# A change to a kernel

A Trainium2 kernel in Tile. Each change is traced through the code before it is run; then its result is given, and at the end why.

## The inputs

From the reference program:

~~~python
D_MODEL = 2048
BATCH = 1
SEQ = 256
DEPTH = 1
FOX_HEADS = 8
FOX_HD = 128
FOX_WIDTH = FOX_HEADS * FOX_HD
Q_BLOCK = 128
MLSTM_HEADS = 4
MLSTM_DQK = 128
MLSTM_DV = 256
MLSTM_QK_WIDTH = MLSTM_HEADS * MLSTM_DQK
MLSTM_V_WIDTH = MLSTM_HEADS * MLSTM_DV
MLSTM_CHUNK = 64
D_FF = 5632
CONV_W = 3
EPS = 1e-6
OFF_FQ = 0
OFF_FK = OFF_FQ + FOX_WIDTH
OFF_FV = OFF_FK + FOX_WIDTH
OFF_FF = OFF_FV + FOX_WIDTH
OFF_MQ = OFF_FF + FOX_HEADS
OFF_MK = OFF_MQ + MLSTM_QK_WIDTH
OFF_MV = OFF_MK + MLSTM_QK_WIDTH
OFF_MO = OFF_MV + MLSTM_V_WIDTH
OFF_MI = OFF_MO + MLSTM_V_WIDTH
OFF_MF = OFF_MI + MLSTM_HEADS
OFF_GA = OFF_MF + MLSTM_HEADS
OFF_GM = OFF_GA + D_MODEL
D_IN = OFF_GM + D_MODEL
kernel_name = "hybrid_fox_mlstm_convffn"
_drawn_inputs = setup_inputs
def setup_inputs(seed: int = 0) -> dict:
    key = jax.random.key(seed)
    ks = jax.random.split(key, 20)
    nrm = lambda k, shape, s: jax.random.normal(k, shape, jnp.float32) * s
    L = DEPTH
    return {
        "x": nrm(ks[0], (BATCH, SEQ, D_MODEL), 1.0),
        "norm1_g": 1.0 + nrm(ks[1], (L, D_MODEL), 0.1),
        "w_in": nrm(ks[2], (L, D_MODEL, D_IN), D_MODEL ** -0.5),
        "fox_f_bias": jnp.linspace(1.0, 4.0, FOX_HEADS, dtype=jnp.float32)[None] + nrm(ks[3], (L, FOX_HEADS), 0.1),
        "q_norm_g": 1.0 + nrm(ks[4], (L, FOX_HD), 0.1),
        "k_norm_g": 1.0 + nrm(ks[5], (L, FOX_HD), 0.1),
        "m_i_bias": nrm(ks[6], (L, MLSTM_HEADS), 0.1),
        "m_f_bias": jnp.linspace(3.0, 6.0, MLSTM_HEADS, dtype=jnp.float32)[None] + nrm(ks[7], (L, MLSTM_HEADS), 0.1),
        "m_norm_g": 1.0 + nrm(ks[8], (L, MLSTM_HEADS, MLSTM_DV), 0.1),
        "w_proj_a": nrm(ks[9], (L, FOX_WIDTH, D_MODEL), FOX_WIDTH ** -0.5),
        "w_proj_m": nrm(ks[10], (L, MLSTM_V_WIDTH, D_MODEL), MLSTM_V_WIDTH ** -0.5),
        "w_out": nrm(ks[11], (L, D_MODEL, D_MODEL), D_MODEL ** -0.5),
        "norm2_g": 1.0 + nrm(ks[12], (L, D_MODEL), 0.1),
        "w_up": nrm(ks[13], (L, D_MODEL, 2 * D_FF), D_MODEL ** -0.5),
        "conv_w": nrm(ks[14], (L, CONV_W, 2 * D_FF), CONV_W ** -0.5),
        "conv_b": nrm(ks[15], (L, 2 * D_FF), 0.02),
        "w_down": nrm(ks[16], (L, D_FF, D_MODEL), D_FF ** -0.5),
    }
def setup_inputs(seed=0):
    import zlib
    import numpy as np
    out = dict(_drawn_inputs(seed))
    spreads = {}
    factors = {'q_norm_g': 3.284, 'k_norm_g': 2.945, 'm_i_bias': 200.0, 'conv_b': 4.05}
    for name, (base, spread) in spreads.items():
        noise = np.random.default_rng([zlib.crc32(name.encode()), seed]).standard_normal(out[name].shape)
        drawn = base * np.exp(spread * noise) if base else spread * noise
        out[name] = __import__('jax').numpy.asarray(drawn.astype(out[name].dtype))
    for name, factor in factors.items():
        out[name] = (out[name] * factor).astype(out[name].dtype)
    return out
~~~

## The kernel

This version passes the check below.

~~~python
from contextlib import ExitStack, nullcontext
import numpy as np
import concourse.bass as bass
import concourse.tile as tile
from concourse import mybir
from concourse._compat import with_exitstack
from concourse.masks import make_causal_mask, make_identity, make_upper_triangular
F32 = mybir.dt.float32
F32R = mybir.dt.float32r
BF16 = mybir.dt.bfloat16
AF = mybir.ActivationFunctionType
ALU = mybir.AluOpType
AX = mybir.AxisListType
P = 128
D = 2048
S = 256
KD = D // P
FH, FD = 8, 128
MH, MDK, MDV = 4, 128, 256
FOXW = FH * FD
MW = MH * MDV
DFF = 5632
NF = DFF // P
EPS = 1e-6
BIG = 1e30
NG = 16
MOG = (348, 346, 346)
PLAIN = "p" * 8
G_PAIRS = "pSpSpSpp"
WO_PAIRS = "pSpSpppp"
Y_PAIRS = "p" + "Sp" * 10 + "p"
N_S = Y_PAIRS.count("S")
C_G1, C_G2, C_QG, C_KG, C_MG, C_CONV = 0, 16, 32, 33, 34, 42
CST = C_CONV + 2 * NF * 4
class Lazy:
    def __init__(self, f):
        self.f = f
    def __getitem__(self, i):
        return self.f(i)
@with_exitstack
def trunk(ctx: ExitStack, tc: tile.TileContext, a):
    nc = tc.nc
    const = ctx.enter_context(tc.tile_pool(name="const", bufs=1))
    wpool = ctx.enter_context(tc.tile_pool(name="wpool", bufs=3))
    big = ctx.enter_context(tc.tile_pool(name="big", bufs=1))
    work = ctx.enter_context(tc.tile_pool(name="work", bufs=2))
    dram = ctx.enter_context(tc.tile_pool(name="dram", bufs=1, space=bass.MemoryType.DRAM))
    psacc = ctx.enter_context(tc.tile_pool(name="psacc", bufs=4, space=bass.MemoryType.PSUM))
    psaux = ctx.enter_context(tc.tile_pool(name="psaux", bufs=4, space=bass.MemoryType.PSUM))
    def acc_tile(name):
        return psacc.tile([P, 512], F32, tag="acc", name=name)
    def aux_tile(name):
        return psaux.tile([P, 512], F32, tag="aux", name=name)
    def a8(name, shape, dtype=F32):
        return big.tile([P, *shape], dtype, tag="a8", bufs=15, name=name)
    def scratch(name, shape, tag="w2k", bufs=4):
        return work.tile(shape, F32, tag=tag, bufs=bufs, name=name)
    def junk_tile(n):
        return work.tile([P, 512], BF16, tag="junk", bufs=1, name="junk")[:, :n]
    def small(name, shape, bufs=4):
        return work.tile(shape, F32, tag=f"s_{name}", bufs=bufs, name=name)
    chunks, subs_of = [], []
    def add_chunk(ap, n, pieces=("whole", "whole")):
        subs_of.extend((len(chunks), i, kind) for i, kind in enumerate(pieces))
        chunks.append((ap, n, ap.tensor.name))
    def add_b(ap, n):
        for i in range(ap.shape[0]):
            add_chunk(ap[i], 4 * n)
    for i in range(8):
        add_chunk(a["w_mog0"][i], 2 * (MOG[0] + MOG[1]))
    add_b(a["w_mog1"], MOG[2])
    def add_pairs(ap, patterns):
        for i, kind in enumerate("".join(patterns)):
            pieces = ("b", "b21", "t13", "t24") if kind == "S" else ("whole", "whole")
            add_chunk(ap[i], 2048, pieces)
    for name in ("w_fox", "w_mqk", "w_mv"):
        add_b(a[name], 512)
    add_pairs(a["w_g"], [PLAIN] + [G_PAIRS] * 3)
    add_b(a["w_p"], 512)
    add_pairs(a["w_out"], [WO_PAIRS] * 2)
    n = len(subs_of)
    add_b(a["w_up"], 512)
    subs_of[n + 1], subs_of[n + 2] = subs_of[n + 2], subs_of[n + 1]
    add_pairs(a["w_dn"], [Y_PAIRS] * 2)
    raws, subs, s_tiles, last_of = {}, {}, {"of": None}, {}
    n_chunk = len(chunks)
    def load_chunk(i, part=None):
        if i >= n_chunk or (i in raws and part != 1):
            return
        src, n, _ = chunks[i]
        if i not in raws:
            raws[i] = wpool.tile([P, 2048], F32, tag="raw", bufs=3, name=f"raw{i}")
        c = slice(0, n) if part is None else slice(part * n // 2, (part + 1) * n // 2)
        nc.sync.dma_start(raws[i][:, c], src[:, c])
    def split_sub(j):
        if j >= len(subs_of) or j in subs:
            return
        i, s, kind = subs_of[j]
        load_chunk(i)
        if j < KD:
            put(hT[j][:, 0, :], hT[j][:, 1, :], xT[j], cst[:, C_G1 + j : C_G1 + j + 1])
        n = 512 if kind == "b21" else chunks[i][1] // 2
        raw, sums = raws[i], s_tiles.get("sums")
        if kind == "whole":
            src = raw[:, s * n : (s + 1) * n]
        elif kind == "b":
            src = raw[:, 512:1536]
            if s_tiles["of"] != chunks[i][2]:
                s_tiles["of"] = chunks[i][2]
                s_tiles["sums"] = a8(f"sums{i}", [2048])
            sums = s_tiles["sums"]
            with tc.issue_after(last_of["up"].ins) if "up" in last_of else nullcontext():
                nc.vector.tensor_tensor(
                    sums[:, :1024].rearrange("p (i c) -> p i c", i=2),
                    raw[:, :512].unsqueeze(1).to_broadcast([P, 2, 512]),
                    src.rearrange("p (i c) -> p i c", i=2), ALU.subtract,
                )
        elif kind == "b21":
            src = raw[:, 1536:]
            nc.vector.tensor_tensor(sums[:, 1024:1536], raw[:, 1024:1536], sums[:, :512], ALU.subtract)
        elif kind == "t13":
            src = sums[:, :1024]
            nc.vector.tensor_tensor(sums[:, 1536:], raw[:, 1536:], sums[:, 1024:1536], ALU.subtract)
        else:
            src = sums[:, 1024:]
        wh = wpool.tile([P, 1024], F32R, tag="wh", bufs=3, name=f"wh{j}")
        wl = wpool.tile([P, 1024], F32R, tag="wl", bufs=3, name=f"wl{j}")
        nc.scalar.activation(wh[:, :n], src, AF.Copy)
        nc.vector.tensor_tensor(wl[:, :n], src, wh[:, :n].bitcast(F32), ALU.subtract)
        subs[j] = (wh[:, :n], wl[:, :n])
    state = {"sub": 0}
    def next_sub(ahead=2):
        j = state["sub"]
        state["sub"] = j + 1
        i = subs_of[j][0]
        for c in range(i, i + 3):
            load_chunk(c)
        for q in range(j, j + ahead):
            split_sub(q)
        return subs.pop(j)
    tasks = []
    def run_tasks(n):
        for _ in range(min(n, len(tasks))):
            tasks.pop(0)()
    def put(hi, lo, src, scale=None):
        if scale is None:
            nc.scalar.activation(hi, src, AF.Copy)
            return nc.vector.tensor_tensor(lo, src, hi.bitcast(F32), ALU.subtract)
        else:
            nc.scalar.activation(hi, src, AF.Copy, scale=scale)
            nc.vector.scalar_tensor_tensor(
                out=lo, in0=src, scalar=scale, in1=hi.bitcast(F32), op0=ALU.mult, op1=ALU.subtract
            )
    def operand(name, n=KD):
        ts = [a8(f"{name}{i}", [4, 2, S], F32R) for i in range((n + 3) // 4)]
        return [ts[k // 4][:, k % 4] for k in range(n)], [
            ts[m // 2][:, 2 * (m % 2) : 2 * (m % 2) + 2] for m in range(n // 2)
        ]
    def put_pair(pair, src):
        return put(pair[:, :, 0, :], pair[:, :, 1, :], src.rearrange("p (k s) -> p k s", k=2))
    def put_sums(src, dst, keep):
        a11, a21, a12, a22 = (src[:, i * P : (i + 1) * P] for i in range(4))
        n = 4 if keep else 3
        sv = scratch("sv", [P, n * P])
        s2, s3, s4 = (sv[:, i * P : (i + 1) * P] for i in range(3))
        s1 = sv[:, 3 * P :] if keep else a21
        nc.vector.tensor_tensor(s3, a21, a11, ALU.subtract)
        nc.vector.tensor_tensor(s1, a21, a22, ALU.add)
        nc.vector.tensor_tensor(s2, s1, a11, ALU.subtract)
        nc.vector.tensor_tensor(s4, a12, s2, ALU.subtract)
        put(dst[0], dst[1], sv)
    def mm(out, lhsT, rhs, start, stop):
        nc.tensor.matmul(out, lhsT, rhs, start=start, stop=stop)
    def product_b(outs, act, k, wh, wl, first, last):
        for tok in range(2):
            t = slice(tok * P, (tok + 1) * P)
            for o, w in zip(outs[tok], wh):
                mm(o, act[k][:, 1, t], w, first, False)
            for o, w in zip(outs[tok], wh):
                mm(o, act[k][:, 0, t], w, False, False)
            for o, w in zip(outs[tok], wl):
                mm(o, act[k][:, 0, t], w, False, last)
    def block_b(name, act, n_k, n, k0=0, per_chunk=1, pool=acc_tile):
        outs = [[pool(f"{name}_{tok}")[:, :n]] for tok in range(2)]
        for k in range(0, n_k, 2):
            wh, wl = next_sub()
            for q in range(2):
                ws = slice(q * n, (q + 1) * n)
                product_b(
                    outs, act, k0 + k + q, [wh[:, ws]], [wl[:, ws]],
                    k + q == 0, k + q == n_k - 1,
                )
            if k % 4 == 2:
                run_tasks(per_chunk)
        return [o[0] for o in outs]
    def products_a(z, act, ks, wh, wl, first, last):
        for q, k in enumerate(ks):
            ws = slice(q * P, (q + 1) * P)
            mm(z, wh[:, ws], act[k].rearrange("p l s -> p (l s)"), first and q == 0, False)
            mm(z[:, :S], wl[:, ws], act[k][:, 0, :], False, last and q == len(ks) - 1)
    def half_a(z, act, s, tasks_per_sub=1):
        wh, wl = next_sub()
        products_a(z, act, range(8 * s, 8 * s + 8), wh, wl, s == 0, s == 1)
        run_tasks(tasks_per_sub)
    def block_a(name, act, pool=acc_tile):
        z = pool(name)
        for s in range(2):
            half_a(z, act, s)
        return z
    def s_block(name, pairs, s_ops, pattern, pools, dst, add=True, per_piece=0):
        q = [[pools[0](f"{name}q{tok}{h}") for h in range(2)] for tok in range(2)]
        ps, late, left = {}, [], pattern.count("S")
        n_s = left
        def prod(out, x, w, c, first, last):
            wh, wl = w[0][:, c * 512 : (c + 1) * 512], w[1][:, c * 512 : (c + 1) * 512]
            mm(out, x[1], wh, first, False)
            mm(out, x[0], wh, False, False)
            mm(out, x[0], wl, False, last)
        def piece():
            w = next_sub(3)
            for _ in range(min(2, len(late))):
                late.pop(0)()
            run_tasks(per_piece)
            return w
        def tt(o, x, y):
            late.append(lambda: nc.vector.tensor_tensor(o, x, y, ALU.add))
        for m, kind in enumerate(pattern):
            def op(i, tok):
                t = slice(tok * P, (tok + 1) * P)
                return pairs[m][:, i, 0, t], pairs[m][:, i, 1, t]
            if kind == "p":
                last = m == len(pattern) - 1
                ws = [piece(), piece()] if last else []
                todo = (
                    [(i, tok, h) for h in range(2) for tok in range(2) for i in range(2)] if last
                    else [(i, tok, h) for i in range(2) for h in range(2) for tok in range(2)]
                )
                for i, tok, h in todo:
                    if i == len(ws):
                        ws.append(piece())
                    prod(q[tok][h], op(i, tok), ws[i], 1 - h, m == 0 and i == 0, last and i == 1)
                continue
            first, last = left == n_s, left == 1
            left -= 1
            s1, s2, s3, s4 = s_ops[m]
            w = piece()
            if first:
                ps = {i: pools[1](f"{name}p{i}") for i in (1, 5, 7, 6)}
            prod(ps[1], op(0, 0), w, 0, first, last)
            prod(q[0][1], s4, w, 1, False, False)
            prod(q[0][0], op(1, 0), piece(), 0, False, False)
            w = piece()
            prod(ps[5], s1, w, 0, first, last)
            prod(ps[7], s3, w, 1, first, last)
            w = piece()
            prod(ps[6], s2, w, 0, first, last)
            prod(q[1][0], op(1, 1), w, 1, False, False)
            if not last:
                continue
            c11, c12, c21, c22 = (dst(tok, h) for tok in range(2) for h in range(2))
            u2 = scratch("u2", [P, 512])
            if add:
                u3 = scratch("u3", [P, 512])
                late.append(lambda: nc.scalar.activation(u2, ps[1], AF.Copy))
                tt(c11, c11, ps[1])
                tt(u2, u2, ps[6])
                tt(u3, u2, ps[7])
                tt(u2, u2, ps[5])
                tt(c21, c21, u3)
                tt(u3, u3, ps[5])
                tt(c12, c12, u2)
                tt(c22, c22, u3)
            else:
                late.append(lambda: nc.scalar.activation(c11, ps[1], AF.Copy))
                tt(u2, c11, ps[6])
                tt(c21, u2, ps[7])
                tt(c12, u2, ps[5])
                tt(c22, c21, ps[5])
        for f in late:
            f()
        return q
    def halves_added(z):
        t = scratch("sum", [P, S], tag="u1k", bufs=5)
        nc.scalar.activation(t, z[:, S:], AF.Copy)
        nc.vector.tensor_tensor(t, t, z[:, :S], ALU.add)
        return t
    cst = const.tile([P, CST], F32, name="cst")
    rows = const.tile([P, NG], F32, name="rows")
    nc.scalar.dma_start(cst[:, :C_CONV], a["cst"][:, :C_CONV])
    xts = [a8(f"xT{i}", [8, S]) for i in range(2)]
    xT = [xts[k // 8][:, k % 8] for k in range(KD)]
    hT, hT_pairs = operand("hT")
    def load_first(i):
        nc.sync.dma_start(
            xts[i // 4][:, 2 * (i % 4) : 2 * (i % 4) + 2, :], a["xT"][:, 2 * i : 2 * i + 2, :]
        )
        load_chunk(i, 0)
        load_chunk(i, 1)
    for i in range(4):
        load_first(i)
    warm = scratch("warm", [P, 512]).bitcast(BF16)[:, :512]
    nc.vector.memset(warm, 0.0)
    ps_warm = aux_tile("ps_warm")
    for _ in range(9):
        nc.tensor.matmul(ps_warm, warm[:, :P], warm, start=True, stop=True)
    first = small("first", [P, 1], 1)
    nc.vector.memset(first, 0.0)
    nc.scalar.activation(first, first, AF.Square)
    ident = const.tile([P, P], F32, name="ident")
    identb = const.tile([P, P], BF16, name="identb")
    upper = const.tile([P, P], F32, name="upper")
    ones = const.tile([P, P], F32, name="ones")
    mhalf = const.tile([P, 8], F32, name="mhalf")
    mask_qk = const.tile([P, P], BF16, name="mask_qk")
    mask_st = const.tile([P, P], BF16, name="mask_st")
    sel = const.tile([3 * 32, FH, P], BF16, name="sel")
    nFT = const.tile([3 * 32, S], BF16, name="nFT")
    MT = const.tile([3 * 32, S], BF16, name="MT")
    def when_there(x):
        return nc.gpsimd.tensor_copy(mhalf[:, :1], x[:, :1].bitcast(F32))
    def make_constants():
        nc.gpsimd.memset(mhalf, -0.5)
        make_identity(nc, ident)
        nc.gpsimd.memset(ones, 1.0)
        make_upper_triangular(nc, upper)
        make_identity(nc, identb)
        make_causal_mask(nc, mask_qk, mask_val=-BIG)
        nc.gpsimd.memset(mask_st, 0.0)
        nc.gpsimd.affine_select(
            out=mask_st, in_=mask_st, compare_op=ALU.is_ge, fill=BIG, base=0, pattern=[[1, P]],
            channel_multiplier=-1,
        )
        nc.gpsimd.memset(MT, 0.0)
        nc.gpsimd.memset(sel, 0.0)
        for i in range(3):
            nc.gpsimd.affine_select(
                out=sel, in_=sel, compare_op=ALU.not_equal, fill=1.0, base=-32 * i,
                pattern=[[-1, FH], [0, P]], channel_multiplier=1,
            )
    def bf16_parts(parts, rest):
        for i, p in enumerate(parts):
            nc.vector.tensor_copy(p, rest)
            if i < 2:
                nc.vector.tensor_tensor(rest, rest, p, ALU.subtract)
    def rsqrt_mean(out, ss, n, tmp):
        nc.vector.tensor_scalar(tmp, ss, 1.0 / n, EPS, ALU.mult, ALU.add)
        nc.gpsimd.tensor_tensor(out, tmp, mhalf[:, : out.shape[1]], ALU.pow)
    rb = const.tile([P, S], F32, name="rb")
    r1, r2 = const.tile([P, 2], F32, name="r1"), const.tile([P, 2], F32, name="r2")
    def add_squares(ss, x):
        nc.scalar.activation(junk_tile(512), x, AF.Square, accum_out=ss)
    def norm(r, ss, n):
        t, v = small("ss", [P, 2], 1), small("v", [P, 2], 1)
        nc.vector.tensor_reduce(t, ss, AX.X, ALU.add)
        rsqrt_mean(r, t, n, v)
    def as_rows(r):
        dg = scratch("dg", [P, S], tag="u1k", bufs=5)
        for tok in range(2):
            nc.vector.tensor_scalar_mul(dg[:, tok * P : (tok + 1) * P], ident, r[:, tok : tok + 1])
        ps = aux_tile("ps_rb")
        mm(ps[:, :S], ones, dg, True, True)
        nc.scalar.activation(rb, ps[:, :S], AF.Copy)
    og = a8("og", [2, MW])
    g16 = const.tile([P, 2, NG], F32, name="g16")
    def gate_evac(z, n, at, c0):
        for tok in range(2):
            r = r1[:, tok : tok + 1]
            if c0:
                nc.vector.scalar_tensor_tensor(
                    out=g16[:, tok, :], in0=z[tok][:, :NG], scalar=r, in1=rows, op0=ALU.mult,
                    op1=ALU.add,
                )
            nc.scalar.activation(og[:, tok, at : at + n - c0], z[tok][:, c0:n], AF.Sigmoid, scale=r)
    xt = [a8(f"xt{tok}", [D]) for tok in range(2)]
    ss1 = const.tile([P, 2, 4], F32, name="ss1")
    z = [[acc_tile(f"mog{c}_{tok}")[:, :n] for c, n in enumerate(MOG[:2])] for tok in range(2)]
    for k in range(KD):
        wh, wl = next_sub()
        for i in range(4, 8) if k == 0 else ():
            load_first(i)
        cols = [slice(0, MOG[0]), slice(MOG[0], MOG[0] + MOG[1])]
        product_b(z, hT, k, [wh[:, c] for c in cols], [wl[:, c] for c in cols], k == 0, k == KD - 1)
        if k == 5:
            with tc.issue_after(when_there(hT[6][:, 1, :]).ins):
                for tok in range(2):
                    nc.gpsimd.dma_start(xt[tok], a["x"][tok * P : (tok + 1) * P, :])
                make_constants()
        if k >= KD // 2:
            tok, q = divmod(k - KD // 2, 4)
            add_squares(ss1[:, tok, q : q + 1], xt[tok][:, q * 512 : (q + 1) * 512])
    nc.gpsimd.dma_start(rows, a["rows"].partition_broadcast(P))
    nc.gpsimd.dma_start(cst[:, C_CONV:], a["cst"][:, C_CONV:])
    tasks.extend([lambda: norm(r1, ss1, D), lambda: as_rows(r1)])
    z2 = block_b("mog2", hT, KD, MOG[2], pool=aux_tile)
    gate_evac([x[0] for x in z], MOG[0], 0, NG)
    gate_evac([x[1] for x in z], MOG[1], MOG[0] - NG, 0)
    gate_evac(z2, MOG[2], MOG[0] + MOG[1] - NG, 0)
    at4 = const.tile([P, 2, MH], F32, name="at4")
    em = const.tile([P, 2, MH], F32, name="em")
    logf = const.tile([P, 2, 12], F32, name="logf")
    Fs = const.tile([P, 2, 12], F32, name="Fs")
    aT, rowM = small("aT", [MH, S], 1), small("rowM", [MH, S], 1)
    def gates_a():
        x = g16[:, :, :12]
        e, u, l, c = (small(n, [P, 2, 12], 1) for n in ("ge", "gu", "gl", "gc"))
        nc.vector.scalar_tensor_tensor(
            out=c, in0=x, scalar=-1.0, in1=x, op0=ALU.mult, op1=ALU.min
        )
        nc.scalar.activation(e, c, AF.Exp)
        nc.vector.tensor_scalar_add(u, e, 1.0)
        nc.scalar.activation(l, u, AF.Ln)
        nc.vector.scalar_tensor_tensor(
            out=c, in0=u, scalar=-1.0, in1=e, op0=ALU.add, op1=ALU.subtract
        )
        nc.vector.reciprocal(u, u)
        nc.vector.tensor_tensor(c, c, u, ALU.mult)
        nc.vector.tensor_tensor(l, l, c, ALU.subtract)
        nc.vector.scalar_tensor_tensor(
            out=logf, in0=x, scalar=0.0, in1=l, op0=ALU.min, op1=ALU.subtract
        )
    def gates_b():
        ps = aux_tile("ps_F")
        mm(ps[:, 0:12], upper, logf[:, 0, :], True, True)
        mm(ps[:, 12:24], ones, logf[:, 0, :], True, False)
        mm(ps[:, 12:24], upper, logf[:, 1, :], False, True)
        nc.vector.tensor_copy(Fs.rearrange("p t c -> p (t c)"), ps[:, :24])
        nF, parts = small("nF", [P, 2, FH], 1), small("parts", [P, 2, 3, 32], 1)
        partb = work.tile([P, 3, 2, FH], BF16, tag="partb", bufs=1, name="partb")
        nc.vector.tensor_scalar_mul(nF, Fs[:, :, :FH], -1.0)
        bf16_parts([partb[:, i] for i in range(3)], nF)
        nc.gpsimd.memset(parts, 0.0)
        for i in range(3):
            nc.vector.tensor_copy(parts[:, :, i, :FH], partb[:, i])
        nc.vector.tensor_tensor(at4, g16[:, :, 12:16], Fs[:, :, FH:12], ALU.subtract)
        psn, psa = aux_tile("ps_nF"), aux_tile("ps_a")
        for tok in range(2):
            t = slice(tok * P, (tok + 1) * P)
            mm(psn[: 3 * 32, t], parts[:, tok].rearrange("p i h -> p (i h)"), ident, True, True)
            mm(psa[:MH, t], at4[:, tok, :], ident, True, True)
        nc.vector.tensor_copy(nFT, psn[: 3 * 32, :S])
        nc.vector.tensor_copy(aT, psa[:MH, :S])
        nc.vector.tensor_tensor_scan(rowM, aT, aT, 0.0, ALU.max, ALU.max)
    def gates_c():
        ps = aux_tile("ps_M")
        for tok in range(2):
            mm(ps[:, tok * MH : (tok + 1) * MH], rowM[:, tok * P : (tok + 1) * P],
               ident[:MH, :MH], True, True)
        bf16_parts([MT[32 * i : 32 * i + MH, :] for i in range(3)], rowM)
        m = small("m", [P, 2, MH], 1)
        nc.vector.tensor_tensor(
            m, Fs[:, :, FH:12], ps[:, : 2 * MH].rearrange("p (t h) -> p t h", h=MH), ALU.add
        )
        nc.scalar.activation(em, m, AF.Exp, scale=-1.0)
    tasks.extend([gates_a, gates_b, gates_c])
    qT, kT, fv = a8("qT", [FH, S]), a8("kT", [FH, S]), a8("fv", [2, FOXW])
    mqkT = a8("mqkT", [2, MH, S])
    mqT, mkT = mqkT[:, 0], mqkT[:, 1]
    mv = big.tile([P, 2, MH, MDV + 2], F32, tag="mv", name="mv")
    nc.gpsimd.memset(mv[:, :, :, MDV:], 1.0)
    def transpose4(src, name):
        ps = aux_tile(name)
        for i in range(4):
            nc.tensor.transpose(ps[:, i * P : (i + 1) * P], src[:, i * P : (i + 1) * P], ident)
        return ps.rearrange("p (i s) -> p i s", i=4)
    def qk_evac(z, dst, b, gcol, scale, name):
        for tok in range(2):
            r = r1[:, tok : tok + 1]
            ss, v, c = (small(n, [P, 4]) for n in ("qss", "qv", "qc"))
            for i in range(4):
                junk = junk_tile(P)
                nc.scalar.activation(
                    junk, z[tok][:, i * P : (i + 1) * P], AF.Square, scale=r,
                    accum_out=ss[:, i : i + 1],
                )
            rsqrt_mean(c, ss, FD, v)
            nc.vector.tensor_scalar_mul(c, c, r)
            qn = scratch("qn", [P, 512])
            nc.vector.tensor_tensor(
                qn.rearrange("p (i d) -> p i d", i=4), z[tok].rearrange("p (i d) -> p i d", i=4),
                c.unsqueeze(2).to_broadcast([P, 4, FD]), ALU.mult,
            )
            def finish(tok=tok, qn=qn):
                ps = transpose4(qn, f"ps_{name}{b}{tok}")
                g = cst[:, gcol : gcol + 1]
                out = dst[:, 4 * b : 4 * b + 4, tok * P : (tok + 1) * P]
                nc.vector.tensor_scalar(out, ps, g, scale, ALU.mult, ALU.mult)
            tasks.append(finish)
    for b in range(2):
        qk_evac(block_b(f"fq{b}", hT, KD, 512), qT, b, C_QG, FD**-0.5, "q")
    for b in range(2):
        qk_evac(block_b(f"fk{b}", hT, KD, 512), kT, b, C_KG, 1.0, "k")
    _, hN_pairs = operand("hN")
    g_sums = [m for m, kind in enumerate(G_PAIRS) if kind == "S"]
    g_ops = {}
    def whole(pair):
        v = scratch("gv", [P, 2, S])
        nc.vector.tensor_tensor(
            v, pair[:, :, 0, :].bitcast(F32), pair[:, :, 1, :].bitcast(F32), ALU.add
        )
        return v
    def normalised(m):
        v = whole(hT_pairs[m])
        nc.vector.tensor_tensor(v, v, rb.unsqueeze(1).to_broadcast([P, 2, S]), ALU.mult)
        put_pair(hN_pairs[m], v.rearrange("p k s -> p (k s)"))
    def gate_sums(m):
        i = g_sums.index(m)
        if i % 2 == 0:
            g_ops["tile"] = a8(f"gs{i}", [2, 2, 512], F32R)
        t, v = g_ops["tile"][:, i % 2], whole(hN_pairs[m])
        put_sums(v.rearrange("p k s -> p (k s)"), (t[:, 0], t[:, 1]), True)
        g_ops[m] = [
            (t[:, 0, c * P : (c + 1) * P], t[:, 1, c * P : (c + 1) * P]) for c in (3, 0, 1, 2)
        ]
    tasks.extend([lambda m=m: normalised(m) for m in range(KD // 2)])
    for b in range(2):
        z = block_b(f"fv{b}", hT, KD, 512)
        for tok in range(2):
            nc.scalar.activation(
                fv[:, tok, b * 512 : (b + 1) * 512], z[tok], AF.Copy, scale=r1[:, tok : tok + 1]
            )
    am, _ = operand("am")
    live = {}
    def fox0(h):
        ps = aux_tile(f"ps_s{h}")
        for q0, n, o in ((0, P, 0), (P, S, P)):
            out = ps[:, o : o + n]
            mm(out, qT[:, h, q0 : q0 + P], kT[:, h, :n], True, False)
            mm(out, sel[:, h, :], nFT[:, :n], False, False)
            mm(ps[:, o + q0 : o + q0 + P], identb, mask_qk, False, True)
        live["s", h] = ps
    def fox1(h):
        ps = live.pop(("s", h))
        p = scratch("p", [P, 512])
        nm, sm = small("nm", [P, 2]), small("sm", [P, 2])
        for i, sl in enumerate((slice(0, P), slice(P, P + S))):
            nc.vector.tensor_reduce(nm[:, i : i + 1], ps[:, sl], AX.X, ALU.max, negate=True)
            nc.scalar.activation(
                p[:, sl], ps[:, sl], AF.Exp, bias=nm[:, i : i + 1], accum_out=sm[:, i : i + 1]
            )
        nc.vector.reciprocal(sm, sm)
        for i, sl in enumerate((slice(0, P), slice(P, P + S))):
            nc.vector.tensor_scalar_mul(p[:, sl], p[:, sl], sm[:, i : i + 1])
        live["p", h] = p
    def fox2(h):
        p = live.pop(("p", h))
        ps = aux_tile(f"ps_t{h}")
        for i in range(3):
            nc.tensor.transpose(ps[:, i * P : (i + 1) * P], p[:, i * P : (i + 1) * P], ident)
        pT = scratch("pT", [P, 512])
        nc.vector.tensor_copy(pT[:, P : 2 * P], ps[:, P : 2 * P])
        nc.vector.tensor_copy(pT[:, 0:P], ps[:, 0:P])
        nc.vector.tensor_copy(pT[:, 2 * P : 3 * P], ps[:, 2 * P : 3 * P])
        live["pT", h] = pT
    def fox3(h):
        pT = live.pop(("pT", h))
        ps = aux_tile(f"ps_o{h}")
        e = slice(h * FD, (h + 1) * FD)
        mm(ps[:, :S], fv[:, 0, e], pT[:, :S], True, False)
        mm(ps[:, P:S], fv[:, 1, e], pT[:, S : S + P], False, True)
        put(am[h][:, 0, :], am[h][:, 1, :], ps[:, :S])
    def pipelined(stages, n):
        for t in range(n + len(stages) - 1):
            for i in range(len(stages) - 1, -1, -1):
                if 0 <= t - i < n:
                    tasks.append(lambda f=stages[i], h=t - i: f(h))
    pipelined((fox0, fox1, fox2, fox3), FH)
    for dst, scale, name in ((mqT, MDK**-0.5, "mq"), (mkT, 1.0, "mk")):
        for h in range(MH):
            t = halves_added(block_a(f"{name}{h}", hT))
            nc.vector.scalar_tensor_tensor(
                out=dst[:, h, :], in0=t, scalar=scale, in1=rb, op0=ALU.mult, op1=ALU.mult
            )
    for b in range(2):
        z = block_b(f"mv{b}", hT, KD, 512, per_chunk=2)
        for tok in range(2):
            nc.scalar.activation(
                mv[:, tok, 2 * b : 2 * b + 2, :MDV],
                z[tok].rearrange("p (h e) -> p h e", h=2), AF.Copy, scale=r1[:, tok : tok + 1],
            )
    def ml0(h):
        ps, pm = aux_tile(f"ps_ks{h}"), aux_tile(f"ps_km{h}")
        for s0, n, o in ((0, S, 0), (P, P, S)):
            mm(ps[:, o : o + n], mkT[:, h, s0 : s0 + P], mqT[:, h, s0 : s0 + n], True, True)
            mm(pm[:, o : o + n], sel[:, h, :], MT[:, s0 : s0 + n], True, False)
            mm(pm[:, o : o + P], identb, mask_st, False, True)
        live["ks", h] = (ps, pm)
    def ml1(h):
        ps, pm = live.pop(("ks", h))
        w = scratch("wt", [P, 512])
        for i, sl in enumerate((slice(0, S), slice(S, S + P))):
            nc.scalar.activation(
                w[:, sl], pm[:, sl], AF.Exp, bias=at4[:, i, h : h + 1], scale=-1.0
            )
        nc.vector.tensor_tensor(w[:, : S + P], w[:, : S + P], ps[:, : S + P], ALU.mult)
        live["wt", h] = w
    def ml2(h):
        w = live.pop(("wt", h))
        n = MDV + 2
        out = [aux_tile(f"ps_n{h}{tok}") for tok in range(2)]
        mm(out[0][:, :n], w[:, :P], mv[:, 0, h, :], True, True)
        mm(out[1][:, :n], w[:, P:S], mv[:, 0, h, :], True, False)
        mm(out[1][:, :n], w[:, S : S + P], mv[:, 1, h, :], False, True)
        live["n", h] = out
    def ml3(h):
        out = live.pop(("n", h))
        dn, ss, v, c = (small(n, [P, 2]) for n in ("dn", "nss", "nv", "nc"))
        mo = scratch("mo", [P, 512])
        for tok in range(2):
            t = slice(tok, tok + 1)
            den = out[tok][:, MDV : MDV + 1]
            nc.vector.tensor_copy(v[:, t], den)
        nc.vector.scalar_tensor_tensor(
            out=dn, in0=v, scalar=-1.0, in1=v, op0=ALU.mult, op1=ALU.max
        )
        nc.vector.tensor_tensor(dn, dn, em[:, :, h], ALU.max)
        nc.vector.reciprocal(dn, dn)
        for tok in range(2):
            t = slice(tok, tok + 1)
            junk = junk_tile(MDV)
            nc.scalar.activation(
                junk, out[tok][:, :MDV], AF.Square, scale=dn[:, t], accum_out=ss[:, t]
            )
        rsqrt_mean(c, ss, MDV, v)
        nc.vector.tensor_tensor(c, c, dn, ALU.mult)
        for tok in range(2):
            nc.vector.scalar_tensor_tensor(
                out=mo[:, tok * MDV : (tok + 1) * MDV], in0=out[tok][:, :MDV],
                scalar=c[:, tok : tok + 1], in1=og[:, tok, h * MDV : (h + 1) * MDV],
                op0=ALU.mult, op1=ALU.mult,
            )
        live["mo", h] = mo
    def ml4(h):
        mo = live.pop(("mo", h))
        ps = aux_tile(f"ps_mt{h}")
        for tok in range(2):
            for i in range(2):
                nc.tensor.transpose(
                    ps[:, i * S + tok * P : i * S + (tok + 1) * P],
                    mo[:, tok * MDV + i * P : tok * MDV + (i + 1) * P], ident,
                )
        for i in range(2):
            c, k = C_MG + 2 * h + i, FH + 2 * h + i
            put(am[k][:, 0, :], am[k][:, 1, :], ps[:, i * S : (i + 1) * S], cst[:, c : c + 1])
    pipelined((ml0, ml1, ml2, ml3, ml4), MH)
    tasks.extend([lambda m=m: gate_sums(m) for m in g_sums])
    gates = []
    for b in range(4):
        gt = a8(f"gate{b}", [2, 1024])
        pools = (acc_tile, aux_tile) if b % 2 == 0 else (aux_tile, acc_tile)
        dst = lambda tok, h, gt=gt: gt[:, tok, h * 512 : (h + 1) * 512]
        q = s_block(f"g{b}", hN_pairs, g_ops, G_PAIRS if b else PLAIN, pools, dst, False, 2)
        if b == 0:
            run_tasks(len(tasks))
        for h in range(2):
            for tok in range(2):
                v, z = dst(tok, h), q[tok][h]
                if b:
                    nc.vector.tensor_tensor(v, v, z, ALU.add)
                nc.scalar.activation(v, v if b else z, AF.Sigmoid)
        gates.append(gt)
    mT, mT_pairs = operand("mT")
    wo_sums = [m for m, kind in enumerate(WO_PAIRS) if kind == "S"]
    wo_tile = a8("ws", [len(wo_sums), 2, 3 * P], F32R)
    wo_ops = {}
    def merged_pair(m, ms):
        ps = (aux_tile if m < 6 else acc_tile)(f"ps_m{m}")
        for i in range(2):
            for tok in range(2):
                c = (2 * m + i) % 4 * P
                nc.tensor.transpose(
                    ps[:, i * S + tok * P : i * S + (tok + 1) * P], ms[tok][:, c : c + P], ident
                )
        if m not in wo_sums:
            put_pair(mT_pairs[m], ps)
            return
        v = scratch("mv", [P, 512])
        nc.scalar.activation(v, ps, AF.Copy)
        t = wo_tile[:, wo_sums.index(m)]
        put_sums(v, (t[:, 0], t[:, 1]), False)
        put_pair(mT_pairs[m], v)
        wo_ops[m] = [(mT_pairs[m][:, 0, 0, P:], mT_pairs[m][:, 0, 1, P:])] + [
            (t[:, 0, c * P : (c + 1) * P], t[:, 1, c * P : (c + 1) * P]) for c in range(3)
        ]
    for b in range(4):
        if b % 2 == 0:
            mg = a8(f"mg{b}", [2, 2, 512])
        ms = [mg[:, b % 2, tok] for tok in range(2)]
        c = slice(b % 2 * 512, (b % 2 + 1) * 512)
        for g in range(2):
            z = block_b(f"p{g}{b}", am, 8, 512, k0=8 * g)
            for tok in range(2):
                gt = gates[2 * g + b // 2][:, tok, c]
                if g == 0:
                    nc.vector.tensor_tensor(ms[tok], z[tok], gt, ALU.mult)
                else:
                    t = scratch("mt", [P, 512])
                    nc.vector.tensor_tensor(t, z[tok], gt, ALU.mult)
                    nc.vector.tensor_tensor(ms[tok], ms[tok], t, ALU.add)
        tasks.extend([lambda m=m, ms=ms: merged_pair(m, ms) for m in (2 * b, 2 * b + 1)])
    x2 = [a8(f"x2{tok}", [D]) for tok in range(2)]
    xs = dram.tile([P, 2, D], F32, name="xs")
    for tok in range(2):
        nc.gpsimd.dma_start(x2[tok], a["x"][tok * P : (tok + 1) * P, :])
    h2, _ = operand("h2")
    ss2 = const.tile([P, 2, 4], F32, name="ss2")
    def transposed(k):
        ps = (aux_tile if k < KD // 2 else acc_tile)(f"ps_h{k}")
        for i in range(2):
            for tok in range(2):
                nc.tensor.transpose(
                    ps[:, i * S + tok * P : i * S + (tok + 1) * P],
                    x2[tok][:, (k + i) * P : (k + i + 1) * P], ident,
                )
        for i in range(2):
            c = C_G2 + k + i
            put(h2[k + i][:, 0, :], h2[k + i][:, 1, :], ps[:, i * S : (i + 1) * S], cst[:, c : c + 1])
    for b in range(2):
        pools = (aux_tile, acc_tile) if b == 0 else (acc_tile, aux_tile)
        dst = lambda tok, h, b=b: x2[tok][:, b * 1024 + h * 512 : b * 1024 + (h + 1) * 512]
        if b == 1:
            late_tasks = list(tasks)
            tasks.clear()
        q = s_block(f"wo{b}", mT_pairs, wo_ops, WO_PAIRS, pools, dst, True, 1 - b)
        if b == 1:
            for f in late_tasks:
                f()
        for h in range(2):
            for tok in range(2):
                v = dst(tok, h)
                nc.vector.tensor_tensor(v, v, q[tok][h], ALU.add)
                add_squares(ss2[:, tok, 2 * b + h : 2 * b + h + 1], v)
        for tok in range(2):
            c = slice(b * 1024, (b + 1) * 1024)
            nc.gpsimd.dma_start(xs[:, tok, c], x2[tok][:, c])
        tasks.extend([lambda k=k: transposed(k) for k in range(8 * b, 8 * b + 8, 2)])
    g_tiles, g_pairs = operand("ghl", NF)
    s_dram = dram.tile([P, N_S * 6 * P], F32R, name="s_dram")
    ubuf = [const.tile([P, S + 2], F32, name=f"u{i}") for i in range(3)]
    for u in ubuf:
        nc.gpsimd.memset(u[:, :2], 0.0)
    def up_evac(f, z):
        u = ubuf[f % 3]
        t = halves_added(z)
        nc.vector.tensor_tensor(u[:, 2:], t, rb, ALU.mult)
        w = [cst[:, C_CONV + 4 * f + i : C_CONV + 4 * f + i + 1] for i in range(4)]
        t = scratch("t", [P, S], tag="u1k", bufs=5)
        nc.scalar.activation(t, u[:, 2:], AF.Identity, scale=w[2], bias=w[3])
        for i in (1, 0):
            nc.vector.scalar_tensor_tensor(
                out=t, in0=u[:, i : i + S], scalar=w[i], in1=t, op0=ALU.mult, op1=ALU.add
            )
        return t
    ups = [aux_tile(f"up{i}") for i in range(2)]
    half_a(ups[0], h2, 0, 2)
    tasks.extend([lambda: norm(r2, ss2, D), lambda: as_rows(r2)])
    half_a(ups[1], h2, 0, 2)
    half_a(ups[0], h2, 1)
    half_a(ups[1], h2, 1)
    n_s = 0
    for j in range(NF):
        for i in range(2):
            z = ups[i] if j == 0 else block_a(f"up{2 * j + i}", h2, aux_tile)
            t = up_evac(2 * j + i, z)
            if i == 0:
                sg = scratch("sg", [P, S], tag="u1k", bufs=5)
                nc.scalar.activation(sg, t, AF.Silu)
        if j % 2 == 0:
            gv = scratch("gv", [P, 512])
        nc.vector.tensor_tensor(gv[:, (j % 2) * S : (j % 2 + 1) * S], sg, t, ALU.mult)
        if j % 2 == 0:
            continue
        m = j // 2
        if Y_PAIRS[m] == "S":
            se = big.tile([P, 2, 3 * P], F32R, tag="mv", name=f"se{m}")
            put_sums(gv, (se[:, 0], se[:, 1]), False)
            nc.gpsimd.dma_start(
                s_dram[:, n_s * 6 * P : (n_s + 1) * 6 * P], se.rearrange("p l c -> p (l c)")
            )
            n_s += 1
        last_of["up"] = put_pair(g_pairs[m], gv)
    s_pos = [m for m, kind in enumerate(Y_PAIRS) if kind == "S"]
    ring = []
    def load_sums():
        i = len(ring) % (N_S // 2) * 12 * P
        if len(ring) < N_S:
            ring.append(a8(f"s_ops{len(ring)}", [12 * P], F32R))
            nc.gpsimd.dma_start(ring[-1], s_dram[:, i : i + 12 * P])
    def sums_of(b, m):
        g, (r, i) = g_pairs[m], divmod(s_pos.index(m) + b * N_S, 2)
        if i == 0:
            load_sums()
        at = [ring[r][:, q * P : (q + 1) * P] for q in range(6 * i, 6 * i + 6)]
        return [(g[:, 0, 0, P:], g[:, 0, 1, P:])] + [(at[c], at[3 + c]) for c in range(3)]
    for _ in range(2):
        load_sums()
    for b in range(2):
        pools = (acc_tile, aux_tile) if b == 0 else (aux_tile, acc_tile)
        xr = big.tile([P, 2, 1024], F32, tag="mv", name=f"xr{b}")
        c0 = b * 1024
        nc.gpsimd.dma_start(xr, xs[:, :, c0 : c0 + 1024])
        dst = lambda tok, h, xr=xr: xr[:, tok, h * 512 : (h + 1) * 512]
        y_ops = Lazy(lambda m, b=b: sums_of(b, m))
        q = s_block(f"y{b}", g_pairs, y_ops, Y_PAIRS, pools, dst)
        for h in range(2):
            for tok in range(2):
                v = dst(tok, h)
                nc.vector.tensor_tensor(v, v, q[tok][h], ALU.add)
                c = c0 + h * 512
                nc.sync.dma_start(a["out"][tok * P : (tok + 1) * P, c : c + 512], v)
def _blocks(w, n, kt=4):
    k, cols = w.shape
    w = w.reshape(k // (kt * P), kt, P, cols // n, n).transpose(3, 0, 2, 1, 4)
    return np.ascontiguousarray(w).reshape(-1, P, kt * n)
def _pairs(w):
    k, n = w.shape
    w = w.reshape(k // (2 * P), 2, P, n // 1024, 2, 512)[:, :, :, :, ::-1]
    return np.ascontiguousarray(w.transpose(3, 0, 2, 1, 4, 5)).reshape(-1, P, 2048)
def _layout(i):
    w_in = np.asarray(i["w_in"])[0]
    o = np.cumsum([0, FOXW, FOXW, FOXW, FH, MH * MDK, MH * MDK, MW, MW, MH, MH, D, D])
    part = [w_in[:, o[n] : o[n + 1]] for n in range(12)]
    fq, fk, fv, ff, mq, mk, mv, mo, mi, mf, ga, gm = part
    mog = np.concatenate([ff, mf, mi, mo], axis=1)
    x = np.asarray(i["x"])[0]
    kp = lambda v: np.asarray(v).reshape(-1, P).T
    w_up = np.asarray(i["w_up"])[0]
    halves = lambda w: np.stack(
        [w[..., :DFF].reshape(*w.shape[:-1], NF, P), w[..., DFF:].reshape(*w.shape[:-1], NF, P)],
        axis=-2,
    ).reshape(*w.shape[:-1], 2 * DFF)
    conv = np.concatenate([np.asarray(i["conv_w"])[0], np.asarray(i["conv_b"])], axis=0)
    conv = halves(conv).reshape(4, 2 * NF, P).transpose(2, 1, 0).reshape(P, -1)
    cst = np.concatenate(
        [kp(i["norm1_g"]), kp(i["norm2_g"]), kp(i["q_norm_g"]), kp(i["k_norm_g"]),
         kp(i["m_norm_g"]), conv], axis=1
    )
    rows = np.concatenate(
        [np.asarray(i[n]).reshape(1, -1) for n in ("fox_f_bias", "m_f_bias", "m_i_bias")],
        axis=1,
    )
    return {
        "x": x,
        "xT": x.reshape(S, KD, P).transpose(2, 1, 0),
        "cst": cst,
        "rows": rows,
        "w_mog0": _blocks(mog[:, : MOG[0] + MOG[1]], MOG[0] + MOG[1], kt=2),
        "w_mog1": _blocks(mog[:, MOG[0] + MOG[1] :], MOG[2]),
        "w_fox": _blocks(np.concatenate([fq, fk, fv], axis=1), 512),
        "w_mqk": _blocks(np.concatenate([mq, mk], axis=1), P, kt=KD),
        "w_mv": _blocks(mv, 512),
        "w_g": _pairs(np.concatenate([ga, gm], axis=1)),
        "w_p": _blocks(np.concatenate([i["w_proj_a"][0], i["w_proj_m"][0]], axis=0), 512),
        "w_out": _pairs(np.asarray(i["w_out"])[0]),
        "w_up": _blocks(halves(w_up), P, kt=KD),
        "w_dn": _pairs(np.asarray(i["w_down"])[0]),
    }
def kernel(**inputs):
    import concourse.bacc as bacc
    from concourse.bass_utils import run_bass_kernel_spmd
    nc = bacc.Bacc("TRN2", target_bir_lowering=False, num_devices=1)
    arrays, aps = {}, {}
    for name, v in _layout(inputs).items():
        v = np.ascontiguousarray(v)
        arrays[f"in_{name}"] = v
        aps[name] = nc.dram_tensor(
            f"in_{name}", v.shape, mybir.dt.from_np(v.dtype), kind="ExternalInput"
        ).ap()
    aps["out"] = nc.dram_tensor("out_y", (S, D), F32, kind="ExternalOutput").ap()
    with tile.TileContext(nc) as tc:
        trunk(tc, aps)
    r = run_bass_kernel_spmd(nc, [arrays], core_ids=[0])
    return np.ascontiguousarray(r.results[0]["out_y"]).reshape(1, S, D)
~~~

## The check

Each version is built for the chip and then run in the instruction-level simulator with its race detector on. The run must end, and the outputs must be finite and agree with the reference within bounds. A version can fail by a data race, a semaphore race, a deadlock, NaN or inf, wrong values, a read of memory that it has not written, or a refusal by the build. The simulator fills memory that was never written with NaN and refuses most reads of bytes that still belong to an earlier tile. Tile gives a tile its slot at its first write; tiles of one tag take their slots in the order in which the code first writes them, while other ready work may be reordered; a deadlock over slots is found when the kernel is built.

## Change 1, to the kernel above

~~~diff
--- before.py
+++ after.py
@@ -345,7 +345,7 @@
     def rsqrt_mean(out, ss, n, tmp):
         nc.vector.tensor_scalar(tmp, ss, 1.0 / n, EPS, ALU.mult, ALU.add)
         nc.gpsimd.tensor_tensor(out, tmp, mhalf[:, : out.shape[1]], ALU.pow)
-    rb = const.tile([P, S], F32, name="rb")
+    rb, rb2 = (const.tile([P, S], F32, name=n) for n in ("rb", "rb2"))
     r1, r2 = const.tile([P, 2], F32, name="r1"), const.tile([P, 2], F32, name="r2")
     def add_squares(ss, x):
         nc.scalar.activation(junk_tile(512), x, AF.Square, accum_out=ss)
@@ -353,13 +353,15 @@
         t, v = small("ss", [P, 2], 1), small("v", [P, 2], 1)
         nc.vector.tensor_reduce(t, ss, AX.X, ALU.add)
         rsqrt_mean(r, t, n, v)
-    def as_rows(r):
+    def as_diagonals(r):
         dg = scratch("dg", [P, S], tag="u1k", bufs=5)
         for tok in range(2):
             nc.vector.tensor_scalar_mul(dg[:, tok * P : (tok + 1) * P], ident, r[:, tok : tok + 1])
+        return dg
+    def as_rows(dg, out):
         ps = aux_tile("ps_rb")
         mm(ps[:, :S], ones, dg, True, True)
-        nc.scalar.activation(rb, ps[:, :S], AF.Copy)
+        nc.scalar.activation(out, ps[:, :S], AF.Copy)
     og = a8("og", [2, MW])
     g16 = const.tile([P, 2, NG], F32, name="g16")
     def gate_evac(z, n, at, c0):
@@ -390,7 +392,7 @@
             add_squares(ss1[:, tok, q : q + 1], xt[tok][:, q * 512 : (q + 1) * 512])
     nc.gpsimd.dma_start(rows, a["rows"].partition_broadcast(P))
     nc.gpsimd.dma_start(cst[:, C_CONV:], a["cst"][:, C_CONV:])
-    tasks.extend([lambda: norm(r1, ss1, D), lambda: as_rows(r1)])
+    tasks.extend([lambda: norm(r1, ss1, D), lambda: as_rows(as_diagonals(r1), rb)])
     z2 = block_b("mog2", hT, KD, MOG[2], pool=aux_tile)
     gate_evac([x[0] for x in z], MOG[0], 0, NG)
     gate_evac([x[1] for x in z], MOG[1], MOG[0] - NG, 0)
@@ -741,7 +743,7 @@
     def up_evac(f, z):
         u = ubuf[f % 3]
         t = halves_added(z)
-        nc.vector.tensor_tensor(u[:, 2:], t, rb, ALU.mult)
+        nc.vector.tensor_tensor(u[:, 2:], t, rb if f % 2 == 0 else rb2, ALU.mult)
         w = [cst[:, C_CONV + 4 * f + i : C_CONV + 4 * f + i + 1] for i in range(4)]
         t = scratch("t", [P, S], tag="u1k", bufs=5)
         nc.scalar.activation(t, u[:, 2:], AF.Identity, scale=w[2], bias=w[3])
@@ -752,7 +754,11 @@
         return t
     ups = [aux_tile(f"up{i}") for i in range(2)]
     half_a(ups[0], h2, 0, 2)
-    tasks.extend([lambda: norm(r2, ss2, D), lambda: as_rows(r2)])
+    def rows_2(out):
+        if "dg2" not in live:
+            live["dg2"] = as_diagonals(r2)
+        as_rows(live["dg2"], out)
+    tasks.extend([lambda: norm(r2, ss2, D), lambda: rows_2(rb), lambda: rows_2(rb2)])
     half_a(ups[1], h2, 0, 2)
     half_a(ups[0], h2, 1)
     half_a(ups[1], h2, 1)
~~~

### Trace

1. The diff, hunk by hunk.
 - Hunk 1: `rb` becomes a pair `rb, rb2`, each `[P, S]` F32 in `const` (bufs=1).
 - Hunk 2: `as_rows(r)` splits into `as_diagonals(r)`, which returns `dg` (tag `u1k`, bufs=5), and `as_rows(dg, out)`, which takes one `aux` bank and writes `out`.
 - Hunk 3: the first norm's task becomes `as_rows(as_diagonals(r1), rb)`.
 - Hunk 4: `up_evac` multiplies by `rb` for even `f` and by `rb2` for odd `f`.
 - Hunk 5: the second norm's list grows from two tasks to three: `norm`, `rows_2(rb)`, `rows_2(rb2)`. The diagonal is kept in `live["dg2"]`.

2. Hunk 1, space and tags. `rb2` adds 256 * 4 = 1024 bytes per partition, which is small growth. Do the two tiles share a slot because one expression makes them? The passing `ubuf = [const.tile([P, S + 2], F32, name=f"u{i}") for i in range(3)]` makes three such tiles in a pool with bufs=1, and all three stay in use through the loop. The names therefore keep them apart, and so do `"rb"` and `"rb2"`.

3. Hunks 2 and 3, the first norm. The arguments of `as_rows(as_diagonals(r1), rb)` are evaluated first, so `dg` is written by two `tensor_scalar_mul`, then `mm(ps[:, :S], ones, dg, True, True)` reads it, then ScalarE copies PSUM to `rb`. These are the same instructions as before, in the same order. Readers of this `rb` are `normalised` and the `mqT`/`mkT` evacuations, and both lie later in the trace. Nothing changes here.

4. Operands of the second norm. The matmul is fp32 by fp32 with an output of 256 fp32, half a bank. The copy goes PSUM to SBUF on ScalarE, which may read PSUM. `rb2` as a VectorE SBUF input starts at partition 0 like `t`. All of it is legal.

5. Who writes `rb2` before the first read? The only writer is `nc.scalar.activation(out, ps[:, :S], AF.Copy)` inside the third task, `rows_2(rb2)`. That task runs only when `run_tasks` pops it, so the queue has to be counted.

6. Queue length on entering the `up` section.
 - `run_tasks(len(tasks))` after gate block 0 empties the queue.
 - In the projection loop each `b` adds two `merged_pair` tasks. Each `block_b` over `n_k` = 8 runs one task at k = 2 and one at k = 6, so a `b` has four run points. At most the two tasks of b = 3 remain.
 - `s_block("wo0", ..., 1 - b)` has per_piece = 1. `WO_PAIRS` has six `p` (two pieces each) and two `S` (four pieces each), so 20 run points. The queue empties, then `transposed(0), (2), (4), (6)` are added.
 - For b = 1 these four move to `late_tasks`, `tasks.clear()` runs, the block has per_piece = 0, and all four are called directly. Then `transposed(8), (10), (12), (14)` are added.
 So exactly four tasks stand in the queue.

7. The four `half_a` calls by hand. `half_a` ends in `run_tasks(tasks_per_sub)`, default 1.
 - `half_a(ups[0], h2, 0, 2)`: runs transposed(8) and (10). Queue: 12, 14.
 - The extend gives: 12, 14, norm, rows_2(rb), rows_2(rb2).
 - `half_a(ups[1], h2, 0, 2)`: runs 12 and 14. Queue: norm, rows_2(rb), rows_2(rb2).
 - `half_a(ups[0], h2, 1)`: runs norm. `h2[8..15]` is written by then, so its operands are in order.
 - `half_a(ups[1], h2, 1)`: runs `rows_2(rb)`, which builds `dg2` and rewrites `rb`. Queue: rows_2(rb2).
 In total six pops are available and seven tasks are queued. The previous list of two new tasks came out exactly even.

8. The loop's first trip, j = 0.
 - i = 0: `z = ups[i] if j == 0 else block_a(...)` takes `ups[0]`; no `block_a` is called, so no task is popped. `up_evac(0, z)` reads `rb`, already the second norm's rows.
 - i = 1: `z = ups[1]`, again no `block_a`. `up_evac(1, z)` has f = 1, f % 2 = 1, and issues `nc.vector.tensor_tensor(u[:, 2:], t, rb2, ALU.mult)`.
 Does anything between pop a task? `up_evac`, `halves_added` and `scratch` never call `run_tasks`. So `rb2` is read with no write to it anywhere earlier in the trace.

9. Next trip, j = 1, i = 0: `block_a("up2", ...)` calls `half_a` with s = 0, whose `run_tasks(1)` finally runs `rows_2(rb2)`. From f = 3 on, `rb2` holds the right rows. The middle trip (f = 45) and the last (f = 87) are sound. Only f = 1 is wrong.

10. Could Tile's dependency tracking repair that? Dependencies follow the order in which the code issues accesses: the copy into `rb2` comes after the multiply, so the only edge between them is write-after-read, holding the write until the read is done. That fixes the wrong order in place instead of reversing it. A tile also gets its slot at first write, and this read precedes that write.

11. The life of `dg2` in tag `u1k`, five slots. After `dg2` come sum0, t0, sg0, sum1, then t1: the fifth allocation after it, needing `dg2`'s slot if that is the one to be recycled. `dg2` is still to be read by the matmul in `rows_2(rb2)`, traced after up2's first half. Could that lock? That matmul needs `ps_rb` in `aux` (up0, up1, ps_rb, up2 hold four; up0's is freed by `halves_added` of f = 0) and weights of a sub split ahead, neither needing t1 in data. Other ready work may be reordered, so the printed lines close no cycle. It is a tight spot, but a secondary one.

12. Weighing. The read in step 8 is fixed by counts in Python and occurs on every schedule. The memory of `rb2` was never written, so the fault is met as a read of unwritten memory. The NaN that would spread through `u`, the convolution and the product with `sg` is its consequence, should the read itself be let through. A stop in the build over the slotless read, or the slot squeeze of step 11, is less likely as the reported failure. The forecast is a failure by reading `rb2` before its first write.

Verdict before the run: it reads memory that it has not written, or goes out of bounds (chance of passing: 3 in 100).

### Result

The version read memory that it had not written, or went out of bounds.

~~~text
RuntimeError: Attempt to read data for sbuf tensor rb2_126 (id: 31) accessed memory that's uninitialized
~~~

## Trying a fix

Steps 7 and 8 found it: `rb2` in the message is the tile read by `up_evac(1, z)`, while six pops serve seven tasks and leave `rows_2(rb2)` queued. One more pop after the last `half_a` writes both row tiles before `up_evac` starts.

~~~diff
--- before.py
+++ after.py
@@ -762,5 +762,5 @@
     half_a(ups[1], h2, 0, 2)
     half_a(ups[0], h2, 1)
-    half_a(ups[1], h2, 1)
+    half_a(ups[1], h2, 1, 2)
     n_s = 0
     for j in range(NF):
~~~

The four calls now pop 2, 2, 1 and 2 tasks, seven in all, so `rb` and `rb2` are both written before f = 0 and f = 1. The aux banks hold up0, up1 and two `ps_rb` tiles, exactly four, and the next tile can take up0's bank after its evacuation. The last read of `dg2` now precedes sum0 in tag `u1k`, which removes the squeeze of step 11. The main risk left is a fault that the stopped run had hidden. Chance of passing: 95 in 100.

The patched version passed the check.

The run confirms that seven pops for seven tasks end the unwritten read; the patched version was not run on a chip. The patch cures the fault and keeps both row tiles and the shared diagonal. It gives up only the place of the second row matmul behind the first half of block `up2`. No other place needs mending, since `rb2` is read only in `up_evac`, whose first call comes after the seventh pop.

## Why change 1 failed

A read sees only writes traced before it, and a deferred task is traced when it is popped, not when it is queued. Tile orders accesses as they are traced, so a write popped later cannot precede the read. Before the change the two new tasks fitted the pops exactly, and both trips at j = 0 read `rb`, which the last pop had rewritten.

A chip would be harmed: the code fixes the read before the write, so f = 1 would be scaled by leftover bytes (not run).

The trace in hindsight. Steps 7 and 8 decided it, and their counts hold, as do the 20 run points of step 6, the last f of 87, and one wrong trip only. The result closes the doubt in step 12 that the build might stop first, since the simulator reported the read. Step 11 errs in one detail: the row matmul reads only `ones` and `dg2`, and the split weights belong to the products of `up2` traced before it. The slot squeeze on `u1k` in that step did not stop the failing version from being built. The patched version removes it, because both reads of `dg2` are traced before sum0, so its pass says nothing more about it.

To carry over. When a change adds an entry to a queue of deferred tasks, count the pops up to the first reader of what the new entry writes, and include trips that skip the popping call, as j = 0 does here.
